# A change to a kernel

A Trainium2 kernel in Tile. Each change is traced through the code before it is run; then its result is given, and at the end why.

## The inputs

From the reference program:

~~~python
D_MODEL = 1024
BATCH = 1
SEQ = 2048
DEPTH = 2
CHUNK = 64
Q_BLOCK = 128
CONV_K = 4
EPS = 1e-6
GLA_HEADS = 4
GLA_DK = 64
GLA_DV = 128
GLA_QK = GLA_HEADS * GLA_DK
GLA_WIDTH = GLA_HEADS * GLA_DV
GLA_GATE_RANK = 16
GLA_GATE_TEMP = 16.0
DIFF_HEADS = 4
DIFF_DH = 64
DIFF_DV = 2 * DIFF_DH
DIFF_QK = DIFF_HEADS * 2 * DIFF_DH
DIFF_WIDTH = DIFF_HEADS * DIFF_DV
MIX_WIDTH = GLA_WIDTH + DIFF_WIDTH
GLA_CONV_WIDTH = 2 * GLA_QK + GLA_WIDTH
SPLIT_SIZES = (GLA_QK, GLA_QK, GLA_WIDTH, GLA_GATE_RANK, GLA_WIDTH,
               DIFF_QK, DIFF_QK, DIFF_WIDTH, DIFF_WIDTH)
IN_WIDTH = 2 * GLA_QK + 2 * GLA_WIDTH + GLA_GATE_RANK + 2 * DIFF_QK + 2 * DIFF_WIDTH
kernel_name = "hybrid_gla_diffattn_adaln_trunk"
_drawn_inputs = setup_inputs
def setup_inputs(seed: int = 0) -> dict:
    key = jax.random.key(seed)
    ks = jax.random.split(key, 18)
    f32 = jnp.float32
    L, D = DEPTH, D_MODEL
    n = lambda k, s, sc: (jax.random.normal(k, s, f32) * sc)
    return {
        "x": n(ks[0], (BATCH, SEQ, D), 1.0),
        "c": n(ks[1], (BATCH, D), 1.0),
        "w_ada": n(ks[2], (L, D, 3 * D), 0.5 * D ** -0.5),
        "b_ada": n(ks[3], (L, 3 * D), 0.02),
        "norm_g": 1.0 + n(ks[4], (L, D), 0.02),
        "w_in": n(ks[5], (L, D, IN_WIDTH), D ** -0.5),
        "conv_w": n(ks[6], (L, CONV_K, GLA_CONV_WIDTH), CONV_K ** -0.5),
        "w_gk": n(ks[7], (L, GLA_GATE_RANK, GLA_QK), GLA_GATE_RANK ** -0.5),
        "b_gk": n(ks[8], (L, GLA_QK), 0.1),
        "gla_norm_g": 1.0 + n(ks[9], (L, GLA_DV), 0.02),
        "qn_g": 1.0 + n(ks[10], (L, DIFF_DH), 0.02),
        "kn_g": 1.0 + n(ks[11], (L, DIFF_DH), 0.02),
        "lam_q1": n(ks[12], (L, DIFF_DH), 0.1),
        "lam_k1": n(ks[13], (L, DIFF_DH), 0.1),
        "lam_q2": n(ks[14], (L, DIFF_DH), 0.1),
        "lam_k2": n(ks[15], (L, DIFF_DH), 0.1),
        "diff_norm_g": 1.0 + n(ks[16], (L, DIFF_DV), 0.02),
        "w_out": n(ks[17], (L, MIX_WIDTH, D), MIX_WIDTH ** -0.5),
    }
def setup_inputs(seed=0):
    import zlib
    import numpy as np
    out = dict(_drawn_inputs(seed))
    spreads = {}
    factors = {'b_ada': 2.755,
     'norm_g': 8.0,
     'w_gk': 3.956,
     'b_gk': 8.0,
     'gla_norm_g': 8.0,
     'qn_g': 8.0,
     'kn_g': 8.0,
     'lam_q1': 8.0,
     'lam_k1': 8.0,
     'lam_q2': 8.0,
     'lam_k2': 8.0,
     'diff_norm_g': 8.0}
    for name, (base, spread) in spreads.items():
        noise = np.random.default_rng([zlib.crc32(name.encode()), seed]).standard_normal(out[name].shape)
        drawn = base * np.exp(spread * noise) if base else spread * noise
        out[name] = __import__('jax').numpy.asarray(drawn.astype(out[name].dtype))
    for name, factor in factors.items():
        out[name] = (out[name] * factor).astype(out[name].dtype)
    return out
~~~

## The kernel

This version passes the check below.

~~~python
import math
from contextlib import ExitStack
import concourse.bass as bass
import concourse.tile as tile
from concourse import mybir
from concourse.masks import make_identity
from concourse._compat import with_exitstack
F32 = mybir.dt.float32
F32R = mybir.dt.float32r
BF16 = mybir.dt.bfloat16
AF = mybir.ActivationFunctionType
ALU = mybir.AluOpType
AX = mybir.AxisListType
PSUM = bass.MemoryType.PSUM
DRAM = bass.MemoryType.DRAM
P = 128
D = 1024
KT = D // P
UT = 512
TT = UT // P
CH = 64
EPS = 1e-6
NEG = -1e30
C_GQ, C_GV, C_GLR, C_GZ, C_D = 0, 512, 1024, 1040, 1552
@with_exitstack
def trunk_kernel(ctx, tc, x, c, w_ada, b_ada, norm_g, w_in, conv_w, w_gk, b_gk, gla_norm_g,
                 qn_g, kn_g, lam_q1, lam_k1, lam_q2, lam_k2, diff_norm_g, w_out, out):
    nc = tc.nc
    L = w_in.shape[0]
    S = x.shape[1]
    NU = S // UT
    xin, outf = x[0], out[0]
    pool = lambda name, bufs, **kw: ctx.enter_context(tc.tile_pool(name=name, bufs=bufs, **kw))
    cst = pool("cst", 1)
    p_h = pool("p_h", 1)
    p_x = pool("p_x", 1)
    p_t = pool("p_t", 4)
    p_raw = pool("p_raw", 5)
    p_w = pool("p_w", 3)
    p_oT = pool("p_oT", 8)
    p_s = pool("p_s", 4)
    p_at = pool("p_at", 2)
    p_kv = pool("p_kv", 5)
    p_q = pool("p_q", 4)
    p_o = pool("p_o", 1)
    p_z = pool("p_z", 3)
    p_sm = pool("p_sm", 4)
    ps_a = pool("ps_a", 4, space=PSUM)
    ps_s = pool("ps_s", 2, space=PSUM)
    ps_t = pool("ps_t", 1, space=PSUM)
    ps_o = pool("ps_o", 1, space=PSUM)
    dram = pool("dram", 1, space=DRAM)
    V, A, G, T = nc.vector, nc.scalar, nc.gpsimd, nc.tensor
    def acc():
        return ps_a.tile([P, 512], F32, tag="acc", name="acc")
    def sc():
        return ps_s.tile([P, 512], F32, tag="sc", name="sc")
    def tp():
        return ps_t.tile([P, 512], F32, tag="tp", name="tp")
    def po():
        return ps_o.tile([P, 512], F32, tag="po", name="po")
    def t2(shape=(P, 512), dt=F32):
        return p_t.tile(list(shape), dt, tag="t2", name="t2")
    ident = cst.tile([P, P], F32, name="ident")
    make_identity(nc, ident)
    ones = cst.tile([P, P], F32, name="ones")
    V.memset(ones, 1.0)
    mhalf = cst.tile([P, 16], F32, name="mhalf")
    V.memset(mhalf, -0.5)
    tri = cst.tile([P, P], F32, name="tri")
    G.memset(tri, 1.0 / 16.0)
    G.affine_select(out=tri, in_=tri, pattern=[[-1, P]], compare_op=ALU.is_gt, fill=0.0, base=0,
                    channel_multiplier=1)
    V.memset(tri[CH:P, 0:CH], 0.0)
    chk = cst.tile([P, 2], F32, name="chk")
    V.memset(chk, 0.0)
    V.memset(chk[0:CH, 0:1], 1.0 / 16.0)
    V.memset(chk[CH:P, 1:2], 1.0 / 16.0)
    mrow = cst.tile([1, P], BF16, name="mrow")
    V.memset(mrow, 0.0)
    V.memset(mrow[:, 0:CH], 1.0)
    mcol = cst.tile([1, CH], BF16, name="mcol")
    V.memset(mcol, NEG)
    R_C, R_N, R_B, R_CW = 0, 8, 8 + 8 * L, 8 + 24 * L
    R_GG, R_Q, R_K, R_DG = 8 + 56 * L, 8 + 57 * L, 8 + 58 * L, 8 + 59 * L
    NR = 8 + 60 * L
    rows = p_s.tile([P, P], F32, tag="s", name="rows")
    if NR < P:
        V.memset(rows, 0.0)
    nc.sync.dma_start(rows[R_C:R_C + 8, :], c.rearrange("o (k p) -> (o k) p", p=P))
    nc.sync.dma_start(rows[R_N:R_N + 8 * L, :], norm_g.rearrange("l (k p) -> (l k) p", p=P))
    for l in range(L):
        nc.sync.dma_start(rows[R_B + 16 * l:R_B + 16 * l + 16, :],
                          b_ada[l, 0:2 * D].rearrange("(k p) -> k p", p=P))
    nc.sync.dma_start(rows[R_CW:R_CW + 32 * L, :], conv_w.rearrange("l j (k p) -> (l j k) p", p=P))
    nc.sync.dma_start(rows[R_GG:R_GG + L, :], gla_norm_g)
    for half in range(2):
        nc.sync.dma_start(rows[R_Q:R_Q + L, half * 64:half * 64 + 64], qn_g)
        nc.sync.dma_start(rows[R_K:R_K + L, half * 64:half * 64 + 64], kn_g)
    nc.sync.dma_start(rows[R_DG:R_DG + L, :], diff_norm_g)
    vec = cst.tile([P, P], F32, name="vec")
    vps = tp()
    T.transpose(vps[:, 0:P], rows, ident)
    V.tensor_copy(vec, vps[:, 0:P])
    cact = cst.tile([P, KT], F32, name="cact")
    A.activation(cact, vec[:, R_C:R_C + KT], AF.Tanh, scale=0.5)
    V.scalar_tensor_tensor(cact, cact, 1.0, vec[:, R_C:R_C + KT], op0=ALU.add, op1=ALU.mult)
    V.tensor_scalar(cact, cact, 0.5, None, op0=ALU.mult)
    class Layer:
        pass
    layers = []
    for l in range(L):
        y = Layer()
        y.lam_init = 0.8 - 0.6 * math.exp(-0.3 * l)
        y.G = cst.tile([P, 1], F32, name=f"G{l}")
        V.scalar_tensor_tensor(y.G, vec[:, R_Q + l:R_Q + l + 1], 0.125, vec[:, R_K + l:R_K + l + 1],
                               op0=ALU.mult, op1=ALU.mult)
        y.gg = cst.tile([P, 1], F32, name=f"gg{l}")
        V.tensor_scalar(y.gg, vec[:, R_GG + l:R_GG + l + 1], 0.5, None, op0=ALU.mult)
        y.dg = cst.tile([P, 1], F32, name=f"dg{l}")
        V.tensor_scalar(y.dg, vec[:, R_DG + l:R_DG + l + 1], 0.5 * (1.0 - y.lam_init), None, op0=ALU.mult)
        y.cw = lambda j, ct, l=l: vec[:, R_CW + 32 * l + 8 * j + ct:R_CW + 32 * l + 8 * j + ct + 1]
        lm = t2((P, 4, 64))
        for i, v_ in enumerate((lam_q1, lam_k1, lam_q2, lam_k2)):
            nc.sync.dma_start(lm[:, i, :], v_[l:l + 1, :].broadcast_to([P, 64]))
        V.tensor_tensor(lm[:, 0, :], lm[:, 0, :], lm[:, 1, :], op=ALU.mult)
        V.tensor_tensor(lm[:, 1, :], lm[:, 2, :], lm[:, 3, :], op=ALU.mult)
        l2 = p_sm.tile([P, 2], F32, tag="l2", name="l2", bufs=1)
        V.tensor_reduce(l2, lm[:, 0:2, :], axis=AX.X, op=ALU.add)
        A.activation(l2, l2, AF.Exp)
        y.nlam = cst.tile([P, 1], F32, name=f"nlam{l}")
        V.tensor_tensor(y.nlam, l2[:, 1:2], l2[:, 0:1], op=ALU.subtract)
        V.tensor_scalar(y.nlam, y.nlam, y.lam_init, None, op0=ALU.subtract)
        layers.append(y)
    def gate_weights(l):
        y = layers[l]
        y.wgk = cst.tile([33, 256], F32, tag="wgk", name=f"wgk{l}")
        nc.sync.dma_start(y.wgk[0:16, :], w_gk[l])
        nc.sync.dma_start(y.wgk[16:32, :], w_gk[l])
        nc.sync.dma_start(y.wgk[32:33, :], b_gk[l:l + 1, :])
        y.wglr = cst.tile([P, KT, 32], F32R, tag="wglr", name=f"wglr{l}")
        gr = t2((P, KT, 16))
        nc.sync.dma_start(gr, w_in[l, :, C_GLR:C_GLR + 16].rearrange("(k p) n -> p k n", p=P))
        V.tensor_copy(y.wglr[:, :, 0:16], gr)
        V.tensor_tensor(y.wglr[:, :, 16:32], gr, y.wglr[:, :, 0:16].bitcast(F32), op=ALU.subtract)
    def ada_part(l, part, wait):
        y = layers[l]
        if part < 2:
            ps = None
        else:
            y.gate = cst.tile([P, D], F32, tag="gate", name=f"gate{l}")
            nc.sync.dma_start(y.gate, b_ada[l:l + 1, 2 * D:3 * D].broadcast_to([P, D]))
        sv = None
        for hf in range(2):
            am = p_x.tile([P, 512], F32, tag="am", name="am", bufs=1)
            for k in range(KT):
                wr = p_raw.tile([P, 512], F32, tag="raw", name="wr")
                nc.sync.dma_start(wr, w_ada[l, k * P:(k + 1) * P, part * D + hf * 512:part * D + hf * 512 + 512])
                if k == 0:
                    V.tensor_scalar(am, wr, cact[:, k:k + 1], None, op0=ALU.mult)
                else:
                    V.scalar_tensor_tensor(am, wr, cact[:, k:k + 1], am, op0=ALU.mult, op1=ALU.add)
                yield ("pe", 0, wait)
            ps = sc()
            if part < 2:
                for j in range(4):
                    T.matmul(ps[:, 2 * j:2 * j + 1], am[:, j * P:(j + 1) * P], ones[:, 0:1], start=True, stop=True)
                c0 = R_B + 16 * l + 8 * part + 4 * hf
                if hf == 0:
                    sv = cst.tile([P, KT], F32, name=f"mod{l}_{part}")
                V.tensor_tensor(sv[:, 4 * hf:4 * hf + 4], ps[:, 0:8].rearrange("p (k o) -> p k o", o=2)[:, :, 0],
                                vec[:, c0:c0 + 4], op=ALU.add)
            else:
                T.matmul(ps, ones, am, start=True, stop=True)
                sl = y.gate[:, hf * 512:hf * 512 + 512]
                V.tensor_tensor(sl, ps, sl, op=ALU.add)
            yield ("pe", 0.9, 1.0)
        if part == 0:
            y.B = sv
        elif part == 1:
            y.A = cst.tile([P, KT], F32, name=f"A{l}")
            V.scalar_tensor_tensor(y.A, sv, 1.0, vec[:, R_N + 8 * l:R_N + 8 * l + 8], op0=ALU.add, op1=ALU.mult)
        done("ada", l, part)
    def ada_first():
        y = layers[0]
        am = p_h.tile([P, 2 * D], F32, tag="hlo", name="am0")
        for k in range(KT):
            wr = p_s.tile([P, 2 * D], F32, tag="s", name="wr0")
            nc.sync.dma_start(wr, w_ada[0, k * P:(k + 1) * P, 0:2 * D])
            if k == 0:
                V.tensor_scalar(am, wr, cact[:, k:k + 1], None, op0=ALU.mult)
            else:
                V.scalar_tensor_tensor(am, wr, cact[:, k:k + 1], am, op0=ALU.mult, op1=ALU.add)
        ps = sc()
        for j in range(2 * KT):
            T.matmul(ps[:, 2 * j:2 * j + 1], am[:, j * P:(j + 1) * P], ones[:, 0:1], start=True, stop=True)
        sv = cst.tile([P, 2 * KT], F32, name="mod0")
        V.tensor_tensor(sv, ps[:, 0:4 * KT].rearrange("p (k o) -> p k o", o=2)[:, :, 0],
                        vec[:, R_B:R_B + 2 * KT], op=ALU.add)
        y.B = sv[:, 0:KT]
        y.A = cst.tile([P, KT], F32, name="A0")
        V.scalar_tensor_tensor(y.A, sv[:, KT:2 * KT], 1.0, vec[:, R_N:R_N + KT], op0=ALU.add, op1=ALU.mult)
        done("ada", 0, 1)
    state = {}
    events = {}
    clock = [0.0]
    def done(*ev):
        events[ev] = clock[0]
    def need(*ev, lag=0.0):
        return ("need", ev, lag)
    def pe(cost, wait=0.0):
        return ("pe", cost, wait)
    def run_streams(streams):
        st = [dict(g=g, ready=0.0, need=None) for g in streams]
        while st:
            for e in st:
                if e["need"] is not None:
                    ev, lag = e["need"]
                    if ev not in events or clock[0] < events[ev] + lag:
                        continue
                    e["need"] = None
                if e["ready"] > clock[0]:
                    continue
                try:
                    y = next(e["g"])
                except StopIteration:
                    st.remove(e)
                    break
                if y[0] == "need":
                    e["need"] = (y[1], y[2])
                else:
                    clock[0] += y[1]
                    e["ready"] = clock[0] + y[2]
                break
            else:
                nxt = []
                for e in st:
                    if e["need"] is not None:
                        ev, lag = e["need"]
                        if ev in events:
                            nxt.append(max(events[ev] + lag, e["ready"]))
                    else:
                        nxt.append(e["ready"])
                assert nxt, [e["need"] for e in st]
                clock[0] = max(min(nxt), clock[0]) + 1e-6
    def split_w(raw):
        hi = p_w.tile([P, 512], F32R, tag="whi", name="whi")
        lo = p_w.tile([P, 512], F32R, tag="wlo", name="wlo")
        A.copy(hi, raw)
        G.tensor_tensor(lo, raw, hi.bitcast(F32), op=ALU.subtract)
        return hi, lo
    def load_w(src, n=None):
        raw = p_raw.tile([P, 512], F32, tag="raw", name="raw")
        dst = raw if n is None else raw.rearrange("p (g n) -> p g n", n=n)
        nc.sync.dma_start(dst, src)
        return raw
    def silu2(dst, ps, shape=(P, 512)):
        th = t2(shape)
        A.activation(th, ps, AF.Tanh, scale=0.5)
        V.scalar_tensor_tensor(dst, th, 1.0, ps, op0=ALU.add, op1=ALU.mult)
    def prep_gen(l, u, xsrc):
        y = layers[l]
        key = l * NU + u
        for pr in range(TT // 2):
            xs = []
            xp = p_s.tile([P, 2, D], F32, tag="s", name="xp")
            nc.sync.dma_start(xp, xsrc(u)[pr * 256:pr * 256 + 256, :].rearrange("(i p) d -> p i d", p=P))
            for i in range(2):
                xt = xp[:, i, :]
                ss = p_sm.tile([P, 1], F32, tag="xss", name="xss")
                junk = t2((P, D), BF16)
                A.activation(junk, xt, AF.Square, accum_out=ss)
                V.tensor_scalar(ss, ss, 1.0 / D, EPS, op0=ALU.mult, op1=ALU.add)
                rs = p_sm.tile([P, 1], F32, tag="xrs", name="xrs")
                G.tensor_tensor(rs, ss, mhalf[:, 0:1], op=ALU.pow)
                V.tensor_scalar(xt, xt, rs, None, op0=ALU.mult)
                xs.append(xt)
            if pr == 0:
                yield need("free_h", key)
                yield need("ada", l, 1)
                state["hhi"] = p_h.tile([P, KT, UT], F32R, tag="hhi", name="hhi")
                state["hlo"] = p_h.tile([P, KT, UT], F32R, tag="hlo", name="hlo")
            else:
                yield pe(0, 8)
            hhi, hlo = state["hhi"], state["hlo"]
            for kk in range(KT // 2):
                ps = tp() if kk % 2 else sc()
                for j in range(2):
                    k = 2 * kk + j
                    for i in range(2):
                        T.transpose(ps[:, j * 256 + i * P:j * 256 + i * P + P], xs[i][:, k * P:(k + 1) * P], ident)
                hf = t2()
                for j in range(2):
                    k = 2 * kk + j
                    A.activation(hf[:, j * 256:j * 256 + 256], ps[:, j * 256:j * 256 + 256], AF.Identity,
                                 scale=y.A[:, k:k + 1], bias=y.B[:, k:k + 1])
                hi = hhi[:, 2 * kk:2 * kk + 2, pr * 256:pr * 256 + 256]
                lo = hlo[:, 2 * kk:2 * kk + 2, pr * 256:pr * 256 + 256]
                hv = hf.rearrange("p (j n) -> p j n", j=2)
                V.tensor_copy(hi, hv)
                V.tensor_tensor(lo, hv, hi.bitcast(F32), op=ALU.subtract)
                yield pe(0.44, 1.2)
        done("h", key)
    def proj_T(l, col, banks):
        hhi, hlo = state["hhi"], state["hlo"]
        for k in range(KT):
            hi, lo = split_w(load_w(w_in[l, k * P:(k + 1) * P, col:col + 512]))
            for j in range(4):
                cs = slice(j * P, (j + 1) * P)
                if k == 0:
                    banks.append(acc())
                T.matmul(banks[j], hi[:, cs], hhi[:, k, :], start=(k == 0), stop=False)
                T.matmul(banks[j], hi[:, cs], hlo[:, k, :], start=False, stop=False)
                T.matmul(banks[j], lo[:, cs], hhi[:, k, :], start=False, stop=(k == KT - 1))
                yield pe(0.65)
    def mm3(bank, ahi, alo, hi, lo, first, last):
        T.matmul(bank, ahi, hi, start=first, stop=False)
        T.matmul(bank, ahi, lo, start=False, stop=False)
        T.matmul(bank, alo, hi, start=False, stop=last)
    def proj_N(load, banks):
        hhi, hlo = state["hhi"], state["hlo"]
        for k in range(KT):
            hi, lo = split_w(load(k))
            for t in range(TT):
                ts_ = slice(t * P, (t + 1) * P)
                if k == 0:
                    banks.append(acc())
                mm3(banks[t], hhi[:, k, ts_], hlo[:, k, ts_], hi, lo, k == 0, k == KT - 1)
                yield pe(0.65)
    def to_oT(blocks, gain):
        ps = tp()
        for t in range(TT):
            T.transpose(ps[:, t * P:(t + 1) * P], blocks[t], ident)
        o2 = p_oT.tile([P, UT], F32, tag="oT", name="oT")
        A.activation(o2, ps, AF.Copy, scale=gain)
        return o2
    GL = {}
    def conv_evac(l, u, grp, banks):
        y = layers[l]
        halo = state["halo"]
        res = []
        for j in range(4):
            ct = 4 * grp + j
            ub = p_t.tile([P, UT + 4], F32, tag="ub", name="ub", bufs=4)
            V.tensor_copy(ub[:, 0:3], halo[:, ct, :])
            A.copy(ub[:, 3:3 + UT], banks[j])
            V.tensor_copy(halo[:, ct, :], ub[:, UT:UT + 3])
            cv = t2()
            V.tensor_scalar(cv, ub[:, 0:UT], y.cw(0, ct), None, op0=ALU.mult)
            for tap in range(1, 4):
                V.scalar_tensor_tensor(cv, ub[:, tap:tap + UT], y.cw(tap, ct), cv, op0=ALU.mult, op1=ALU.add)
            if ct < 2:
                dst = GL["qT"][:, ct, :]
            else:
                dst = p_q.tile([P, UT], F32, tag="qk", name="uT", bufs=4)
            silu2(dst, cv)
            res.append(dst)
        return res
    def gla_gen(l, u):
        y = layers[l]
        key = l * NU + u
        yield need("h", key, lag=2.0)
        if key:
            yield need("attn", key - 1, 3)
        hhi, hlo = state["hhi"], state["hlo"]
        if u == 0:
            state["halo"] = cst.tile([P, 8, 3], F32, tag="halo", name=f"halo{l}")
            V.memset(state["halo"], 0.0)
            s0 = p_sm.tile([P, 2, P], F32, tag="S", name="S", bufs=3)
            V.memset(s0, 0.0)
            state["S"] = s0
        gps = po()
        for k in range(KT):
            T.matmul(gps[0:32, :], y.wglr[:, k, :], hhi[:, k, :], start=(k == 0), stop=False)
            T.matmul(gps[0:32, :], y.wglr[:, k, :], hlo[:, k, :], start=False, stop=(k == KT - 1))
        gT = p_q.tile([33, 512], F32, tag="qk", name="gT", bufs=4)
        V.memset(gT[32:33, :], 1.0)
        V.tensor_copy(gT[0:32, :], gps[0:32, :])
        yield pe(3.5, 1.5)
        la = p_q.tile([P, TT, 256], F32, tag="q", name="la")
        for pr in range(2):
            yp = sc()
            for i in range(2):
                t = 2 * pr + i
                T.matmul(yp[:, i * 256:i * 256 + 256], gT[:, t * P:(t + 1) * P], y.wgk, start=True, stop=True)
            e1 = t2()
            A.activation(e1, yp, AF.Abs)
            A.activation(e1, e1, AF.Exp, scale=-1.0)
            A.activation(e1, e1, AF.Ln, bias=1.0)
            V.scalar_tensor_tensor(la[:, 2 * pr:2 * pr + 2, :].rearrange("p a n -> p (a n)"), yp, 0.0, e1,
                                   op0=ALU.min, op1=ALU.subtract)
        yield pe(1.8, 6.5)
        E = p_q.tile([P, TT, 256], F32, tag="q", name="E")
        for pr in range(2):
            bp = sc()
            for i in range(2):
                t = 2 * pr + i
                T.matmul(bp[:, i * 256:i * 256 + 256], tri, la[:, t, :], start=True, stop=True)
            A.activation(E[:, 2 * pr:2 * pr + 2, :].rearrange("p a n -> p (a n)"), bp, AF.Exp)
        yield pe(1.8)
        ap_ = tp()
        for pair in range(2):
            for t in range(TT):
                o_ = pair * 8 + 2 * t
                T.matmul(ap_[:, o_:o_ + 2], la[:, t, pair * P:pair * P + P], chk, start=True, stop=True)
        a_sb = p_sm.tile([P, 2, 8], F32, tag="a_sb", name="a_sb", bufs=2)
        A.activation(a_sb.rearrange("p a n -> p (a n)"), ap_[:, 0:16], AF.Exp)
        GL["qT"] = p_q.tile([P, 2, UT], F32, tag="q", name="qT")
        qT = GL["qT"]
        yield pe(1.8)
        done("gate", key)
        yield need("conv", key, 0, lag=8.0)
        cvs = GL["cv0"]
        vN = p_s.tile([P, TT, 512], F32, tag="s", name="vN")
        def tr(src):
            ps = tp()
            for t in range(TT):
                T.transpose(ps[:, t * P:(t + 1) * P], src[:, t * P:(t + 1) * P], ident)
            return ps.rearrange("p (t n) -> p t n", t=TT)
        for j in range(2):
            pv = tr(cvs[2 + j])
            ek = E[:, :, j * P:(j + 1) * P]
            V.tensor_tensor(ek, pv, ek, op=ALU.mult)
            yield pe(0.44, 3.0)
        done("ktr", key)
        yield need("conv", key, 1, lag=5.0)
        cvs = GL["cv1"]
        for j in range(4):
            pv = tr(cvs[j])
            A.copy(vN[:, :, j * P:(j + 1) * P], pv)
            yield pe(0.44, 3.0)
        done("vtr", key)
        Sp = state["S"]
        ss = p_sm.tile([P, TT, 4], F32, tag="gss", name="gss", bufs=2)
        wv = p_sm.tile([P, TT, 4], F32, tag="gw", name="gw", bufs=2)
        osb = p_o.tile([P, TT, 512], F32, tag="osb", name="osb")
        for t in range(TT):
            ops_ = [po(), tp()]
            for par in range(2):
                cidx = 2 * t + par
                rs = slice(par * CH, par * CH + CH)
                up = sc()
                for hd in range(4):
                    hs = slice((hd % 2) * 64, (hd % 2) * 64 + 64)
                    T.matmul(up[hs, (hd // 2) * P:(hd // 2) * P + P], E[rs, t, hd * 64:hd * 64 + 64],
                             vN[rs, t, hd * P:(hd + 1) * P], start=True, stop=True)
                Sn = p_sm.tile([P, 2, P], F32, tag="S", name="S", bufs=3)
                for pair in range(2):
                    V.scalar_tensor_tensor(Sn[:, pair, :], Sp[:, pair, :], a_sb[:, pair, cidx:cidx + 1],
                                           up[:, pair * P:pair * P + P], op0=ALU.mult, op1=ALU.add)
                Sp = Sn
                yield pe(0.87, 0.9)
                for hd in range(4):
                    hs = slice((hd % 2) * 64, (hd % 2) * 64 + 64)
                    T.matmul(ops_[hd % 2][rs, (hd // 2) * P:(hd // 2 + 1) * P],
                             qT[hs, hd // 2, cidx * CH:cidx * CH + CH], Sp[hs, hd // 2, :], start=True, stop=True)
                yield pe(0.87)
            sq = t2()
            for i in range(2):
                A.activation(sq[:, i * 256:i * 256 + 256], ops_[i][:, 0:256], AF.Square)
            V.tensor_reduce(ss[:, t, :], sq.rearrange("p (a n) -> p a n", a=4), axis=AX.X, op=ALU.add)
            V.tensor_scalar(ss[:, t, :], ss[:, t, :], 1.0 / P, 4096.0 * EPS, op0=ALU.mult, op1=ALU.add)
            G.tensor_tensor(wv[:, t, :], ss[:, t, :], mhalf[:, 0:4], op=ALU.pow)
            for i in range(2):
                V.tensor_tensor(osb[:, t, :].rearrange("p (a b n) -> p b a n", b=2, n=P)[:, i],
                                ops_[i][:, 0:256].rearrange("p (a n) -> p a n", n=P),
                                wv[:, t, 2 * i:2 * i + 2].unsqueeze(2).to_broadcast([P, 2, P]), op=ALU.mult)
            yield pe(0, 3.0)
        state["S"] = Sp
        GL["osb"] = osb
        done("scan", key)
        yield need("gz", key, lag=3.0)
        for hd in range(4):
            oTs[key, hd] = to_oT([osb[:, t, hd * P:(hd + 1) * P] for t in range(TT)], y.gg)
            yield pe(0.44, 1.5)
        done("oT", key, 0)
    KD = [[dram.tile([P, 2, UT], F32, name=f"kd{u}_{h}") for h in range(4)] for u in range(NU - 1)]
    VD = [[dram.tile([P, TT, P], F32, name=f"vd{u}_{h}") for h in range(4)] for u in range(NU - 1)]
    XD = [dram.tile([UT, D], F32, name=f"xd{u}") for u in range(NU)]
    oTs = {}
    HD = {}
    def head_evac(l, u, hd, banks):
        key = l * NU + u
        ss = p_sm.tile([P, TT, 4], F32, tag="qss", name="qss", bufs=2)
        rq = p_sm.tile([P, TT, 4], F32, tag="rq", name="rq", bufs=2)
        sz = p_z.tile([P, TT, P], F32, tag="z", name="z")
        Vt = p_kv.tile([P, TT, P], F32, tag="V", name="Vt")
        qk = []
        for t in range(TT):
            rw = p_t.tile([P, 256], F32, tag="rw", name="rw", bufs=4)
            A.copy(rw, banks[t][:, 0:256])
            th = p_t.tile([P, P], F32, tag="th", name="th", bufs=2)
            A.activation(th, banks[t][:, 384:512], AF.Tanh, scale=0.5)
            V.scalar_tensor_tensor(sz[:, t, :], th, 1.0, banks[t][:, 384:512], op0=ALU.add, op1=ALU.mult)
            V.tensor_copy(Vt[:, t, :], banks[t][:, 256:384])
            sq = p_t.tile([P, 256], F32, tag="sq", name="sq", bufs=2)
            A.activation(sq, rw, AF.Square)
            V.tensor_reduce(ss[:, t, :], sq.rearrange("p (a n) -> p a n", a=4), axis=AX.X, op=ALU.add)
            V.tensor_scalar(ss[:, t, :], ss[:, t, :], 1.0 / 64, EPS, op0=ALU.mult, op1=ALU.add)
            G.tensor_tensor(rq[:, t, :], ss[:, t, :], mhalf[:, 0:4], op=ALU.pow)
            n = p_q.tile([P, 4, 2, 64], F32, tag="qk", name="qk", bufs=4)
            V.tensor_tensor(n, rw.rearrange("p (a n) -> p a n", a=4).unsqueeze(2)
                            .to_broadcast([P, 4, 2, 64]),
                            rq[:, t, :].unsqueeze(2).unsqueeze(3).to_broadcast([P, 4, 2, 64]), op=ALU.mult)
            qk.append(n)
        HD[key, hd] = (qk, Vt, sz)
    def qk_gen(l, u, hd):
        y = layers[l]
        key = l * NU + u
        yield need("hev", key, hd, lag=6.0)
        qk, Vt, sz = HD.pop((key, hd))
        qh = p_q.tile([P, 2, UT], F32R, tag="q", name="qh")
        ql = p_q.tile([P, 2, UT], F32R, tag="q", name="ql")
        Kt = p_kv.tile([P, 2, UT], F32R, tag="K", name="Kt")
        for g in range(4):
            ps = tp()
            for t in range(TT):
                T.transpose(ps[:, t * P:(t + 1) * P], qk[t][:, g].rearrange("p a n -> p (a n)"), ident)
            if g < 2:
                A.activation(qh[:, g, :], ps, AF.Copy, scale=y.G)
                V.scalar_tensor_tensor(ql[:, g, :], ps, y.G, qh[:, g, :].bitcast(F32), op0=ALU.mult, op1=ALU.subtract)
            else:
                A.copy(Kt[:, g - 2, :], ps)
                V.tensor_tensor(Kt[64:128, g - 2, :], ps[64:128, :], Kt[64:128, g - 2, :].bitcast(F32), op=ALU.subtract)
            yield pe(0.44, 1.5)
        if u < NU - 1:
            nc.sync.dma_start(KD[u][hd], Kt.bitcast(F32))
            nc.sync.dma_start(VD[u][hd], Vt)
        HD[key, hd, "q"] = (qh, ql, Kt, Vt, sz)
        done("qkT", key, hd)
    def attn_gen(l, u, hd):
        y = layers[l]
        key = l * NU + u
        yield need("qkT", key, hd)
        qh, ql, Kt, Vt, sz = HD.pop((key, hd, "q"))
        Ks, Vs = [], []
        for j in range(u):
            a = p_kv.tile([P, 2, UT], F32R, tag="K", name="Kj")
            nc.sync.dma_start(a.bitcast(F32), KD[j][hd])
            b = p_kv.tile([P, TT, P], F32, tag="V", name="Vj")
            nc.sync.dma_start(b, VD[j][hd])
            Ks.append(a)
            Vs.append(b)
        Ks.append(Kt)
        Vs.append(Vt)
        ops_ = po()
        q_s, q_l, q_t = {}, {}, {}
        def scores(qt, m):
            nk = u * UT + (qt + 1) * P
            qs = slice(qt * P, qt * P + P)
            if m == 0:
                q_l[qt] = p_sm.tile([P, 2], F32, tag="ls", name="ls")
            ls = q_l[qt]
            s = p_s.tile([P, S], F32, tag="s", name="s")
            mx = p_sm.tile([P, 4], F32, tag="mx", name="mx")
            for j in range(u + 1):
                n = UT if j < u else (qt + 1) * P
                ps = sc()
                T.matmul(ps[:, 0:n], qh[:, m, qs], Ks[j][:, m, 0:n], start=True, stop=False)
                T.matmul(ps[:, 0:n], ql[:, m, qs], Ks[j][:, m, 0:n], start=False, stop=(j < u))
                if j == u:
                    T.matmul(ps[:, n - CH:n], mrow, mcol, start=False, stop=True)
                V.tensor_scalar(s[:, j * UT:j * UT + n], ps[:, 0:n], -1.0, None if j == 0 else mx[:, j - 1:j],
                                op0=ALU.mult, op1=ALU.min, accum_out=mx[:, j:j + 1])
                yield pe(max(n * 0.00085, 0.22), 0.2)
            A.activation(s[:, 0:nk], s[:, 0:nk], AF.Exp, scale=-1.0, bias=mx[:, u:u + 1],
                         accum_out=ls[:, m:m + 1])
            q_s[qt, m] = s
            if m == 1:
                r = p_sm.tile([P, 2], F32, tag="r", name="r")
                V.reciprocal(r[:, 0:1], ls[:, 1:2])
                V.scalar_tensor_tensor(r[:, 0:1], r[:, 0:1], y.nlam, ls[:, 0:1], op0=ALU.mult, op1=ALU.mult)
                V.scalar_tensor_tensor(r[:, 1:2], ls[:, 0:1], EPS, ls[:, 0:1], op0=ALU.mult, op1=ALU.mult)
                at, b = q_s.pop((qt, 0)), q_s.pop((qt, 1))
                for c0 in range(0, nk, 512):
                    c1 = min(nk, c0 + 512)
                    V.scalar_tensor_tensor(at[:, c0:c1], b[:, c0:c1], r[:, 0:1], at[:, c0:c1],
                                           op0=ALU.mult, op1=ALU.add)
                q_t[qt] = (at, r, clock[0] + 0.6 + 0.00083 * nk + 0.4 + 0.5 + 0.8)
        def pv(qt):
            at, r, t0 = q_t.pop(qt)
            nk = u * UT + (qt + 1) * P
            qs = slice(qt * P, qt * P + P)
            nb = nk // P
            o_ = ops_[:, qs]
            if t0 > clock[0]:
                yield pe(0, t0 - clock[0])
            prev = None
            def mmv(g0, w, aT):
                for i in range(w):
                    T.matmul(o_, aT[:, i * P:(i + 1) * P], Vs[g0 // 4][:, i, :],
                             start=(g0 + i == 0), stop=(g0 + i == nb - 1))
            for g0 in range(0, nb, 4):
                w = min(4, nb - g0)
                ps = tp()
                for i in range(w):
                    T.transpose(ps[:, i * P:(i + 1) * P], at[:, (g0 + i) * P:(g0 + i + 1) * P], ident)
                aT = p_at.tile([P, 512], F32, tag="aT", name="aT")
                A.copy(aT[:, 0:w * P], ps[:, 0:w * P])
                yield pe(0.11 * w, 0 if prev else 0.9)
                if prev:
                    mmv(*prev)
                    yield pe(0.22 * prev[1], 0.2)
                prev = (g0, w, aT)
            if nb > 4:
                yield pe(0, 0.7)
            mmv(*prev)
            yield pe(0.22 * prev[1])
            junk = p_t.tile([P, P], F32, tag="th", name="junk", bufs=2)
            ss = p_sm.tile([P, 2], F32, tag="oss", name="oss")
            A.activation(junk, o_, AF.Square, accum_out=ss[:, 0:1])
            V.scalar_tensor_tensor(ss[:, 1:2], ss[:, 0:1], 1.0 / P, r[:, 1:2], op0=ALU.mult, op1=ALU.add)
            wq = p_sm.tile([P, 1], F32, tag="wq", name="wq")
            G.tensor_tensor(wq, ss[:, 1:2], mhalf[:, 0:1], op=ALU.pow)
            V.scalar_tensor_tensor(sz[:, qt, :], o_, wq, sz[:, qt, :], op0=ALU.mult, op1=ALU.mult)
        seq = [(qt, m) for qt in range(TT) for m in range(2)]
        order = [("s", 0), ("s", 1), ("s", 2), ("s", 3)]
        for qt in range(TT):
            order.append(("c", qt))
            for x_ in (2 * qt + 4, 2 * qt + 5):
                if x_ < 2 * TT:
                    order.append(("s", x_))
        for k_, i in order:
            if k_ == "s":
                yield from scores(*seq[i])
            else:
                yield from pv(i)
        yield pe(0, 3.5)
        oTs[key, 4 + hd] = to_oT([sz[:, t, :] for t in range(TT)], y.dg)
        yield pe(0.44)
        done("oT", key, 4 + hd)
        done("attn", key, hd)
    def src_in(u):
        return xin[u * UT:(u + 1) * UT, :]
    def src_d(u):
        return XD[u]
    def dst_out(u):
        return outf[u * UT:(u + 1) * UT, :]
    def io(l):
        return (src_in if l == 0 else src_d), (dst_out if l == L - 1 else src_d)
    def dense_gen(l, u):
        y = layers[l]
        key = l * NU + u
        yield need("h", key, lag=2.0)
        for grp in range(2):
            banks = []
            yield from proj_T(l, C_GQ + 512 * grp, banks)
            if grp == 0:
                yield need("gate", key)
            else:
                yield need("ktr", key)
            GL[f"cv{grp}"] = conv_evac(l, u, grp, banks)
            done("conv", key, grp)
        for hd in range(4):
            def ld(k, hd=hd):
                src = w_in[l, k * P:(k + 1) * P, C_D:C_D + 2048].rearrange("p (g n) -> p g n", n=512)
                return load_w(src[:, :, hd * P:hd * P + P], n=P)
            banks = []
            yield from proj_N(ld, banks)
            if hd == 0:
                yield need("vtr", key)
            else:
                yield need("qkT", key, hd - 1)
            if hd >= 2:
                yield need("attn", key, hd - 2)
            head_evac(l, u, hd, banks)
            done("hev", key, hd)
        banks = []
        yield from proj_N(lambda k: load_w(w_in[l, k * P:(k + 1) * P, C_GZ:C_GZ + 512]), banks)
        done("free_h", key + 1)
        osb = GL["osb"]
        for t in range(TT):
            sz = t2()
            silu2(sz, banks[t])
            G.tensor_tensor(osb[:, t, :], osb[:, t, :], sz, op=ALU.mult)
        done("gz", key)
        xsrc, xdst = io(l)
        for hf in range(2):
            cs = slice(hf * 512, hf * 512 + 512)
            banks = []
            for n_, k in enumerate((4, 5, 6, 0, 1, 2, 3, 7)):
                yield need("oT", key, 0 if k < 4 else k, lag=0.8)
                if n_ == 4:
                    rt = p_o.tile([P, TT, 512], F32, tag="osb", name="rt")
                    nc.sync.dma_start(rt, xsrc(u)[:, cs].rearrange("(t p) n -> p t n", p=P))
                raw = load_w(w_out[l, k * P:(k + 1) * P, cs])
                hi, lo = split_w(raw)
                oh = p_oT.tile([P, UT], F32R, tag="oh", name="oh", bufs=2)
                ol = p_oT.tile([P, UT], F32R, tag="ol", name="ol", bufs=2)
                A.copy(oh, oTs[key, k])
                V.tensor_tensor(ol, oTs[key, k], oh.bitcast(F32), op=ALU.subtract)
                for t in range(TT):
                    ts_ = slice(t * P, (t + 1) * P)
                    if n_ == 0:
                        banks.append(acc())
                    mm3(banks[t], oh[:, ts_], ol[:, ts_], hi, lo, n_ == 0, n_ == KT - 1)
                    yield pe(0.65)
            yield need("ada", l, 2)
            xo = xdst(u)[:, cs].rearrange("(t p) n -> p t n", p=P)
            for t in range(TT):
                gy = t2()
                V.tensor_tensor(gy, banks[t], y.gate[:, cs], op=ALU.mult)
                G.tensor_tensor(rt[:, t, :], gy, rt[:, t, :], op=ALU.add)
                if t % 2:
                    nc.sync.dma_start(xo[:, t - 1:t + 1, :], rt[:, t - 1:t + 1, :])
        done("x", key)
    def chain(*gens):
        for g in gens:
            yield from g
    def attn_stream():
        for l in range(L):
            for u in range(NU):
                yield need("scan", l * NU + u)
                for hd in range(4):
                    yield from attn_gen(l, u, hd)
    def qk_stream():
        for l in range(L):
            for u in range(NU):
                yield need("scan", l * NU + u)
                for hd in range(4):
                    yield from qk_gen(l, u, hd)
    def gla_stream():
        for l in range(L):
            for u in range(NU):
                yield from gla_gen(l, u)
    def prep_stream():
        for l in range(L):
            for u in range(NU):
                if l > 0:
                    yield need("x", (l - 1) * NU + u)
                yield from pg if l == u == 0 else prep_gen(l, u, io(l)[0])
    def dense_stream():
        for l in range(L):
            for u in range(NU):
                yield from dense_gen(l, u)
    def ada_stream():
        yield need("h", 0)
        yield need("conv", 0, 1)
        yield from ada_part(0, 2, 0.0)
        for l in range(1, L):
            yield need("h", (l - 1) * NU + max(NU - 3, 0))
            yield from ada_part(l, 0, 4.0)
            yield from ada_part(l, 1, 4.0)
            yield need("gate", l * NU - 1)
            gate_weights(l)
            yield need("x", l * NU - 1)
            yield from ada_part(l, 2, 1.0)
    done("free_h", 0)
    if True:
        gate_weights(0)
        pg = prep_gen(0, 0, src_in)
        next(pg)
        ada_first()
        run_streams([qk_stream(), attn_stream(), gla_stream(), prep_stream(), ada_stream(), dense_stream()])
_INS = ['x', 'c', 'w_ada', 'b_ada', 'norm_g', 'w_in', 'conv_w', 'w_gk', 'b_gk', 'gla_norm_g', 'qn_g', 'kn_g',
        'lam_q1', 'lam_k1', 'lam_q2', 'lam_k2', 'diff_norm_g', 'w_out']
def kernel(**inputs):
    import numpy as _np
    import concourse.bacc as _bacc
    import concourse.tile as _tile
    from concourse import mybir as _mybir
    from concourse.bass_utils import run_bass_kernel_spmd as _run
    nc = _bacc.Bacc("TRN2", target_bir_lowering=False, num_devices=1, dynamic_dma_scratch_size=1024)
    arrays, args = {}, []
    for name in _INS:
        a = _np.ascontiguousarray(inputs[name])
        arrays[f"in_{name}_dram"] = a
        args.append(nc.dram_tensor(f"in_{name}_dram", a.shape, _mybir.dt.from_np(a.dtype), kind="ExternalInput").ap())
    shape = inputs['x'].shape
    args.append(nc.dram_tensor("out_0_dram", shape, _mybir.dt.float32, kind="ExternalOutput").ap())
    with _tile.TileContext(nc) as tc:
        trunk_kernel(tc, *args)
    r = _run(nc, [arrays], core_ids=[0])
    return r.results[0]["out_0_dram"]
~~~

## The check

Each version is built for the chip and then run in the instruction-level simulator with its race detector on. The run must end, and the outputs must be finite and agree with the reference within bounds. A version can fail by a data race, a semaphore race, a deadlock, NaN or inf, wrong values, a read of memory that it has not written, or a refusal by the build. The simulator fills memory that was never written with NaN and refuses most reads of bytes that still belong to an earlier tile. Tile gives a tile its slot at its first write; tiles of one tag take their slots in the order in which the code first writes them, while other ready work may be reordered; a deadlock over slots is found when the kernel is built. The race detector takes semaphore waits and drains, with what follows from them, as order. Queue order serves between TensorE's matmuls and transposes, except in the row-tile case below; on another engine it does not order a compute instruction's write after an earlier compute instruction's read, whatever the distance. It also counts as data races, when nothing orders them, two engines on one PSUM bank and 32-partition quadrant, reads included; two matmuls from different row tiles of one tiling mode into one bank and quadrant; and two Pool instructions in which different Q7 cores both read or both write the same 16 partitions, the cores being counted from each operand's start partition. A wait on an engine's compute instruction covers its earlier compute instructions. Most reads of SBUF or PSUM bytes last written under another tensor's name are refused, padding included.

## Change 1, to the kernel above

~~~diff
--- before.py
+++ after.py
@@ -35,15 +35,15 @@
     p_h = pool("p_h", 1)
     p_x = pool("p_x", 1)
     p_t = pool("p_t", 4)
-    p_raw = pool("p_raw", 5)
+    p_raw = pool("p_raw", 4)
     p_w = pool("p_w", 3)
     p_oT = pool("p_oT", 8)
     p_s = pool("p_s", 4)
     p_at = pool("p_at", 2)
     p_kv = pool("p_kv", 5)
-    p_q = pool("p_q", 4)
+    p_q = pool("p_q", 6)
     p_o = pool("p_o", 1)
-    p_z = pool("p_z", 3)
+    p_z = pool("p_z", 2)
     p_sm = pool("p_sm", 4)
     ps_a = pool("ps_a", 4, space=PSUM)
     ps_s = pool("ps_s", 2, space=PSUM)
@@ -261,12 +261,14 @@
     def prep_gen(l, u, xsrc):
         y = layers[l]
         key = l * NU + u
+        if key:
+            yield need("free_h", key)
         for pr in range(TT // 2):
             xs = []
-            xp = p_s.tile([P, 2, D], F32, tag="s", name="xp")
-            nc.sync.dma_start(xp, xsrc(u)[pr * 256:pr * 256 + 256, :].rearrange("(i p) d -> p i d", p=P))
             for i in range(2):
-                xt = xp[:, i, :]
+                t = 2 * pr + i
+                xt = p_q.tile([P, D], F32, tag="q", name="xt")
+                nc.sync.dma_start(xt, xsrc(u)[t * P:(t + 1) * P, :])
                 ss = p_sm.tile([P, 1], F32, tag="xss", name="xss")
                 junk = t2((P, D), BF16)
                 A.activation(junk, xt, AF.Square, accum_out=ss)
@@ -276,7 +278,8 @@
                 V.tensor_scalar(xt, xt, rs, None, op0=ALU.mult)
                 xs.append(xt)
             if pr == 0:
-                yield need("free_h", key)
+                if key == 0:
+                    yield pe(0)
                 yield need("ada", l, 1)
                 state["hhi"] = p_h.tile([P, KT, UT], F32R, tag="hhi", name="hhi")
                 state["hlo"] = p_h.tile([P, KT, UT], F32R, tag="hlo", name="hlo")
@@ -341,7 +344,7 @@
         res = []
         for j in range(4):
             ct = 4 * grp + j
-            ub = p_t.tile([P, UT + 4], F32, tag="ub", name="ub", bufs=4)
+            ub = p_t.tile([P, UT + 4], F32, tag="ub", name="ub", bufs=2)
             V.tensor_copy(ub[:, 0:3], halo[:, ct, :])
             A.copy(ub[:, 3:3 + UT], banks[j])
             V.tensor_copy(halo[:, ct, :], ub[:, UT:UT + 3])
@@ -360,16 +363,14 @@
         y = layers[l]
         key = l * NU + u
         yield need("h", key, lag=2.0)
-        if key:
-            yield need("attn", key - 1, 3)
         hhi, hlo = state["hhi"], state["hlo"]
         if u == 0:
             state["halo"] = cst.tile([P, 8, 3], F32, tag="halo", name=f"halo{l}")
             V.memset(state["halo"], 0.0)
-            s0 = p_sm.tile([P, 2, P], F32, tag="S", name="S", bufs=3)
+            s0 = p_sm.tile([P, 2, P], F32, tag="S", name="S", bufs=4)
             V.memset(s0, 0.0)
             state["S"] = s0
-        gps = po()
+        gps = sc()
         for k in range(KT):
             T.matmul(gps[0:32, :], y.wglr[:, k, :], hhi[:, k, :], start=(k == 0), stop=False)
             T.matmul(gps[0:32, :], y.wglr[:, k, :], hlo[:, k, :], start=False, stop=(k == KT - 1))
@@ -377,7 +378,7 @@
         V.memset(gT[32:33, :], 1.0)
         V.tensor_copy(gT[0:32, :], gps[0:32, :])
         yield pe(3.5, 1.5)
-        la = p_q.tile([P, TT, 256], F32, tag="q", name="la")
+        la = p_o.tile([P, TT, 256], F32, tag="osb", name="la")
         for pr in range(2):
             yp = sc()
             for i in range(2):
@@ -411,7 +412,7 @@
         done("gate", key)
         yield need("conv", key, 0, lag=8.0)
         cvs = GL["cv0"]
-        vN = p_s.tile([P, TT, 512], F32, tag="s", name="vN")
+        vN = p_o.tile([P, TT, 512], F32, tag="osb", name="vN")
         def tr(src):
             ps = tp()
             for t in range(TT):
@@ -433,9 +434,9 @@
         Sp = state["S"]
         ss = p_sm.tile([P, TT, 4], F32, tag="gss", name="gss", bufs=2)
         wv = p_sm.tile([P, TT, 4], F32, tag="gw", name="gw", bufs=2)
-        osb = p_o.tile([P, TT, 512], F32, tag="osb", name="osb")
+        osb = vN
         for t in range(TT):
-            ops_ = [po(), tp()]
+            Ss = []
             for par in range(2):
                 cidx = 2 * t + par
                 rs = slice(par * CH, par * CH + CH)
@@ -444,28 +445,31 @@
                     hs = slice((hd % 2) * 64, (hd % 2) * 64 + 64)
                     T.matmul(up[hs, (hd // 2) * P:(hd // 2) * P + P], E[rs, t, hd * 64:hd * 64 + 64],
                              vN[rs, t, hd * P:(hd + 1) * P], start=True, stop=True)
-                Sn = p_sm.tile([P, 2, P], F32, tag="S", name="S", bufs=3)
+                Sn = p_sm.tile([P, 2, P], F32, tag="S", name="Sn", bufs=4)
                 for pair in range(2):
                     V.scalar_tensor_tensor(Sn[:, pair, :], Sp[:, pair, :], a_sb[:, pair, cidx:cidx + 1],
                                            up[:, pair * P:pair * P + P], op0=ALU.mult, op1=ALU.add)
                 Sp = Sn
+                Ss.append(Sn)
                 yield pe(0.87, 0.9)
-                for hd in range(4):
-                    hs = slice((hd % 2) * 64, (hd % 2) * 64 + 64)
-                    T.matmul(ops_[hd % 2][rs, (hd // 2) * P:(hd // 2 + 1) * P],
-                             qT[hs, hd // 2, cidx * CH:cidx * CH + CH], Sp[hs, hd // 2, :], start=True, stop=True)
-                yield pe(0.87)
-            sq = t2()
             for i in range(2):
-                A.activation(sq[:, i * 256:i * 256 + 256], ops_[i][:, 0:256], AF.Square)
-            V.tensor_reduce(ss[:, t, :], sq.rearrange("p (a n) -> p a n", a=4), axis=AX.X, op=ALU.add)
-            V.tensor_scalar(ss[:, t, :], ss[:, t, :], 1.0 / P, 4096.0 * EPS, op0=ALU.mult, op1=ALU.add)
-            G.tensor_tensor(wv[:, t, :], ss[:, t, :], mhalf[:, 0:4], op=ALU.pow)
-            for i in range(2):
+                ops_ = po()
+                hs = slice(i * 64, i * 64 + 64)
+                for par in range(2):
+                    c0 = (2 * t + par) * CH
+                    for pair in range(2):
+                        T.matmul(ops_[par * CH:par * CH + CH, pair * P:(pair + 1) * P], qT[hs, pair, c0:c0 + CH],
+                                 Ss[par][hs, pair, :], start=True, stop=True)
+                sq = p_t.tile([P, 256], F32, tag="sq", name="sq", bufs=2)
+                A.activation(sq, ops_[:, 0:256], AF.Square)
+                sl = ss[:, t, 2 * i:2 * i + 2]
+                V.tensor_reduce(sl, sq.rearrange("p (a n) -> p a n", a=2), axis=AX.X, op=ALU.add)
+                V.tensor_scalar(sl, sl, 1.0 / P, 4096.0 * EPS, op0=ALU.mult, op1=ALU.add)
+                G.tensor_tensor(wv[:, t, 2 * i:2 * i + 2], sl, mhalf[:, 0:2], op=ALU.pow)
                 V.tensor_tensor(osb[:, t, :].rearrange("p (a b n) -> p b a n", b=2, n=P)[:, i],
-                                ops_[i][:, 0:256].rearrange("p (a n) -> p a n", n=P),
+                                ops_[:, 0:256].rearrange("p (a n) -> p a n", n=P),
                                 wv[:, t, 2 * i:2 * i + 2].unsqueeze(2).to_broadcast([P, 2, P]), op=ALU.mult)
-            yield pe(0, 3.0)
+                yield pe(0.87, 3.0)
         state["S"] = Sp
         GL["osb"] = osb
         done("scan", key)
@@ -492,7 +496,7 @@
             th = p_t.tile([P, P], F32, tag="th", name="th", bufs=2)
             A.activation(th, banks[t][:, 384:512], AF.Tanh, scale=0.5)
             V.scalar_tensor_tensor(sz[:, t, :], th, 1.0, banks[t][:, 384:512], op0=ALU.add, op1=ALU.mult)
-            V.tensor_copy(Vt[:, t, :], banks[t][:, 256:384])
+            A.copy(Vt[:, t, :], banks[t][:, 256:384])
             sq = p_t.tile([P, 256], F32, tag="sq", name="sq", bufs=2)
             A.activation(sq, rw, AF.Square)
             V.tensor_reduce(ss[:, t, :], sq.rearrange("p (a n) -> p a n", a=4), axis=AX.X, op=ALU.add)
@@ -543,7 +547,6 @@
             Vs.append(b)
         Ks.append(Kt)
         Vs.append(Vt)
-        ops_ = po()
         q_s, q_l, q_t = {}, {}, {}
         def scores(qt, m):
             nk = u * UT + (qt + 1) * P
@@ -582,7 +585,7 @@
             nk = u * UT + (qt + 1) * P
             qs = slice(qt * P, qt * P + P)
             nb = nk // P
-            o_ = ops_[:, qs]
+            o_ = po()[:, 0:P]
             if t0 > clock[0]:
                 yield pe(0, t0 - clock[0])
             prev = None
@@ -642,7 +645,7 @@
         y = layers[l]
         key = l * NU + u
         yield need("h", key, lag=2.0)
-        for grp in range(2):
+        def gla_proj(grp):
             banks = []
             yield from proj_T(l, C_GQ + 512 * grp, banks)
             if grp == 0:
@@ -651,29 +654,39 @@
                 yield need("ktr", key)
             GL[f"cv{grp}"] = conv_evac(l, u, grp, banks)
             done("conv", key, grp)
-        for hd in range(4):
-            def ld(k, hd=hd):
+        def head_proj(hd):
+            def ld(k):
                 src = w_in[l, k * P:(k + 1) * P, C_D:C_D + 2048].rearrange("p (g n) -> p g n", n=512)
                 return load_w(src[:, :, hd * P:hd * P + P], n=P)
             banks = []
             yield from proj_N(ld, banks)
-            if hd == 0:
+            if hd == 3:
+                done("free_h", key + 1)
+            if hd == 1:
                 yield need("vtr", key)
-            else:
+            if hd >= 1:
                 yield need("qkT", key, hd - 1)
             if hd >= 2:
                 yield need("attn", key, hd - 2)
             head_evac(l, u, hd, banks)
             done("hev", key, hd)
-        banks = []
-        yield from proj_N(lambda k: load_w(w_in[l, k * P:(k + 1) * P, C_GZ:C_GZ + 512]), banks)
-        done("free_h", key + 1)
-        osb = GL["osb"]
-        for t in range(TT):
-            sz = t2()
-            silu2(sz, banks[t])
-            G.tensor_tensor(osb[:, t, :], osb[:, t, :], sz, op=ALU.mult)
-        done("gz", key)
+        def gate_proj():
+            banks = []
+            yield from proj_N(lambda k: load_w(w_in[l, k * P:(k + 1) * P, C_GZ:C_GZ + 512]), banks)
+            yield need("scan", key)
+            osb = GL["osb"]
+            for t in range(TT):
+                sz = t2()
+                silu2(sz, banks[t])
+                G.tensor_tensor(osb[:, t, :], osb[:, t, :], sz, op=ALU.mult)
+            done("gz", key)
+        yield from head_proj(0)
+        yield from gla_proj(0)
+        yield from gla_proj(1)
+        yield from head_proj(1)
+        yield from head_proj(2)
+        yield from gate_proj()
+        yield from head_proj(3)
         xsrc, xdst = io(l)
         for hf in range(2):
             cs = slice(hf * 512, hf * 512 + 512)
@@ -710,13 +723,11 @@
     def attn_stream():
         for l in range(L):
             for u in range(NU):
-                yield need("scan", l * NU + u)
                 for hd in range(4):
                     yield from attn_gen(l, u, hd)
     def qk_stream():
         for l in range(L):
             for u in range(NU):
-                yield need("scan", l * NU + u)
                 for hd in range(4):
                     yield from qk_gen(l, u, hd)
     def gla_stream():
~~~

### Trace

**1. Diff, hunk by hunk.**
- Pools: `raw` 5→4, `q` 4→6, `z` 3→2.
- `prep_gen`: `free_h` is awaited first; x goes into four `q` tiles `xt` instead of two `s` tiles.
- `conv_evac`: `ub` 4→2.
- `gla_gen`: `need("attn", key - 1, 3)` is gone; `S` has 4 slots; `gps` moves from `po` to `sc`; `la` and `vN` move to tag `osb` (one slot); `osb = vN`; the scan output is produced per `i` from one `po()`.
- `head_evac`: the V copy moves to ScalarE.
- `attn_gen`: `po()` is taken per `qt`.
- `dense_gen`: the order becomes head 0, GLA 0, GLA 1, heads 1 and 2, gate, head 3; `free_h` follows head 3's projection.
- The attention and qk streams lose `need("scan")`.

**2. Space.** Bytes per partition: cst about 9248, p_h 32768, p_x 2048, p_t 8192+4160+4096+1024+2048=19520, p_raw 8192, p_w 12288, p_oT 24576, p_s 32768, p_at 4096, p_kv 30720, p_q 24576+8192=32768, p_o 8192, p_z 4096, p_sm about 5664. The sum is about 226944. 224 KiB is 229376, less 1024 of requested scratch 228352. It fits by about 1.4 KB; the change itself adds 992.

**3. Scan arithmetic and PSUM.** For one `i`, all four matmuls read rows `hs = i*64..i*64+63`, so a bank of `po` sees one row tile. Outputs at `par*CH` fill rows 0–63 and 64–127, columns 0–255. `ss` and `wv` columns `2*i:2*i+2` match the old layout of `a=4`. `Ss` keeps both new states; the old one makes three live of 4 `S` slots. The last reader of `vN[:, t]` is `up`, for both `par`, before `osb[:, t]` is overwritten, and t+1 reads other columns. Values are unchanged.

**4. ScalarE V copy, `ub`, `gps`.** `A.copy(Vt[:, t, :], banks[t][:, 256:384])` reads fp32 PSUM into SBUF, which the engine may do. `ub` is released inside each j. `gps[0:32]` in `sc` is copied out at once and its evacuation depends on `gT`, tag `qk`, whose holders are released by `qk_gen`.

**5. `z` with two slots.** Does head hd's `sz` wait on an attention still to be emitted? Head 2 needs `attn` 0, head 3 needs `attn` 1, and the next unit's head 0 follows the output projection, which needed `oT` 4 to 7. Closed by `if hd >= 2: yield need("attn", key, hd - 2)`.

**6. `h` lifetime.** Head 3 is the last projection of a unit, and `done("free_h", key + 1)` stands after it; gate and GLA projections precede it. The new prep writes come later in code.

**7. Tag `q`.** The `xt` tiles free after their transposes, which need `tp`/`sc` and the `hhi` slot. `qT` and `E` end with the scan. Six slots cover `E`, `qT` and two heads' `qh`/`ql`, so no cycle appears from this tag alone.

**8. Tag `osb`, one slot.** Writers in code order within a unit: `la`, `vN` (the scan output too), `rt` for hf 0, `rt` for hf 1. Is the next unit's `la` always after both `rt`? Its stream now waits only for `yield need("h", key, lag=2.0)`. `h` of key+1 follows `free_h`, set when head 3's projection is emitted, before the output projection. So `la(key+1)` can fall among the `rt` tiles.

**9. Timing by the stream clock, from `free_h` = 0.** Take unit 1 or 2 with attention 2 finished.
- Dense: `head_evac` 3, then k = 4, 5, 6, 0, each 4 × 0.65 = 2.6. The DMA into `rt` is at `n_ == 4`, about 10 to 18 with sharing. It then does 1, 2, 3 and stops at k = 7, on `oT(key, 7)`.
- Attention 3: `hev` lag 6, four qk steps of about 1.9, start near 14. Eight score passes and four `pv` follow, each with softmax waits, so it ends near 40 to 55.
- Prep of key+1: 4 × 1.64, then 8, then 4 × 1.64: about 21. Lag 2, `gps` 3.5 + 1.5: `la(key+1)` near 28 to 32.

So `rt` (hf 0) is written first, then `la`, while head 3's attention is still being emitted.

**10. What waits then.** `la` cannot get its slot until `rt` is released. `rt`'s last access is the store after `gy`, which needs the k = 7 matmuls, hence `oT(key, 7)`, hence all of attention 3. In front of `la`, `yp = sc()` has been written twice: both `sc` slots are held until
`V.scalar_tensor_tensor(la[:, 2 * pr:...], yp, 0.0, e1, ...)` reads them. A later score's `ps = sc()` must follow in tag order. The chain is: `la` → `rt` → attention 3 → `sc` → `yp` → `la`. Reordering of other ready work does not help, since slots go in code order.

**11. A second loop if scores are already out.** `bp = sc()` and `ap_ = tp()` read `la`, and `tp` has one slot. Any `pv` transpose or `to_oT` of head 3 emitted after `ap_` (about 10 after `la`) stands behind it, again below `rt`. `to_oT(key, 7)` comes after a 3.5 wait, so it is likely late enough.

**12. Could the order be harmless?** If `la` is emitted before `rt`, it takes the slot after `to_oT` of the old `vN`, and `ap_` frees it. If attention 3 finished before `la`, there is no loop. At u = 0 attention is short and might escape; at u = 3 a late attention 2 could delay `rt`. Across seven following units with changing lengths, missing the window every time looks unlikely. With `la` in `osb`, the removed `need("attn", key - 1, 3)` was the only line excluding it.

**13. Weighing.** No certain value or bounds fault was found. A slot cycle on `osb` with `sc` or `tp` is expected to be met while the kernel is built, before any simulation. The doubt is the exact clock at which `la` and `rt` are emitted. Forecast: a deadlock over slots.

Verdict before the run: it deadlocks (chance of passing: 33 in 100).

### Result

The version deadlocked.

~~~text
DeadlockException: Deadlock detected!
Tile halo1_13541 (needed by I-13542, InstMemset from kernel.py::369) is waiting for a slot of tag 'halo' of pool 'cst' (bufs=1); all of that tag's slots are held by halo0_392.
Tile wgk1_10039 (needed by I-10040, InstDMACopy from kernel.py::138) is waiting for a slot of tag 'wgk' of pool 'cst' (bufs=1); all of that tag's slots are held by wgk0_219.
Tile gate1_14409 (needed by I-14410, InstDMACopy from kernel.py::152) is waiting for a slot of tag 'gate' of pool 'cst' (bufs=1); all of that tag's slots are held by gate0_1271.
Tile ub_7334 (needed by I-7335, InstTensorCopy from kernel.py::348) is waiting for a slot of tag 'ub' (without tag= or offset=, a tile's tag is its name) of pool 'p_t' (bufs=2); all of that tag's slots are held by ub_7310, ub_7322.
Tile whi_6704 (needed by I-6706, InstTensorCopy from kernel.py::249) is waiting for a slot of tag 'whi' (without tag= or offset=, a tile's tag is its name) of pool 'p_w' (bufs=3); all of that tag's slots are held by whi_6620, whi_6656, whi_6682.
Tile raw_6792 (needed by I-6793, InstDMACopy from kernel.py::255) is waiting for a slot of tag 'raw' (without tag= or offset=, a tile's tag is its name) of pool 'p_raw' (bufs=4); all of that tag's slots are held by raw_6702, raw_6724, raw_6748, raw_6770.
Tile sc_6451 (needed by I-6452, InstMatmult from kernel.py::562) is waiting for a slot of tag 'sc' (without tag= or offset=, a tile's tag is its name) of pool 'ps_s' (bufs=2); all of that tag's slots are held by sc_6435, sc_6443.
Tile la_6434 (needed by I-6442, InstTensorScalarPtr from kernel.py::391) is waiting for a slot of tag 'osb' of pool 'p_o' (bufs=1); all of that tag's slots are held by rt_6200.
If the tiles on a line above must be live at the same time, raise bufs= for their tag or give some of them another tag.
  line 782, in kernel: with _tile.TileContext(nc) as tc:
~~~

## Trying a fix

Steps 8 to 10 hold: `la_6434` wants `osb`, held by `rt_6200`; `sc_6435` and `sc_6443` await `la`, and score tile `sc_6451` queues behind them. `la` needs another tag; `q` has room. Likewise `gT` may meet four live `qk` tiles, and scan's `po()` an open attention one.

~~~diff
--- before.py
+++ after.py
@@ -364,4 +364,6 @@
         key = l * NU + u
         yield need("h", key, lag=2.0)
+        if key:
+            yield need("qkT", key - 1, 3)
         hhi, hlo = state["hhi"], state["hlo"]
         if u == 0:
@@ -379,5 +381,5 @@
         V.tensor_copy(gT[0:32, :], gps[0:32, :])
         yield pe(3.5, 1.5)
-        la = p_o.tile([P, TT, 256], F32, tag="osb", name="la")
+        la = p_q.tile([P, TT, 256], F32, tag="q", name="la")
         for pr in range(2):
             yp = sc()
@@ -454,5 +456,5 @@
                 yield pe(0.87, 0.9)
             for i in range(2):
-                ops_ = po()
+                ops_ = tp()
                 hs = slice(i * 64, i * 64 + 64)
                 for par in range(2):
~~~

In code order `q` peaks at six: two heads' `qh`/`ql` plus two `xt`, or `la` and `E`, or `E` and `qT`. `vN` now follows both `rt` tiles. `tp` is never held over a yield, and `po` serves attention alone. No bytes are added, since `la` fills 4096 of a 4096-byte slot. The wait on `qkT` cannot close a loop. The remaining doubt is the narrow space total and whatever the deadlock hid from simulation. Chance of passing: 82 in 100.

The patched version passed the check.

The run confirms that the three hunks together build and give right values in the simulator; the patched version was not run on a chip. The move of `la` cures the slot cycle. The wait on `qkT` adds more order than the message calls for, and the scan gives up `po`; neither was tested alone.

## Why change 1 failed

The rule is in the message: a tile waits while all slots of its tag are held. That slots go in code order is how Tile works, so where two streams share a one-slot tag, the holder's release must not depend on work that stands behind the waiting tile. Before the change `la` was in tag `q`, and `need("attn", key - 1, 3)` held the next unit's `gla_gen` until head 3's attention was emitted.

On a chip. The build stops while the instructions are being ordered, so no program exists and nothing reaches a chip.

The trace in hindsight. Steps 8 to 10 decided it; step 10's chain is the one in the message, though that the attention in it is head 3's is likely only. False: step 2, "the change itself adds 992". With its own 4160 for two `ub` slots the change is -2048 + 8192 - 2048 - 4160 + 1024 = 960. Step 9's clock figures are estimates. The result settles the doubt left in step 12, whether the window is met. Step 11's `tp` loop is not in the message, so it was not shown; in the patched version `la`, which `bp` and `ap_` read, does not wait on `osb`.

To carry over. When a tile moves to a tag shared with another stream, or a wait between the streams is removed, list the tag's writers in emission order. Check whether the release of a holder needs work that stands behind the waiting tile, for example a PSUM slot that the waiting tile's inputs already hold.
